# A change to a kernel

A Trainium2 kernel in Tile for eight cores. Each change is traced through the code before it is run; then its result is given, and at the end why.

## The inputs

From the reference program:

~~~python
D_MODEL = 2048
BATCH = 1
SEQ = 1024
DEPTH = 1
CHUNK = 64
EPS = 1e-6
D_A = D_MODEL // 2
A_HEADS = 8
A_DK = D_A // A_HEADS
A_DV = D_A // A_HEADS
D_B = D_MODEL // 2
CONV_W = 3
N_BRANCH = 2
IN_SIZES = (D_A, D_A, D_A, D_A, D_B, D_B, D_B, D_B)
IN_COLS = sum(IN_SIZES)
kernel_name = "hgrn2_shortconv_gated_hybrid"
_drawn_inputs = setup_float32
def setup_float32(seed: int = 0) -> dict:
    key = jax.random.key(0)
    ks = jax.random.split(key, 16)
    f32 = jnp.float32
    nrm = lambda k, shape, scale: (jax.random.normal(k, shape, f32) * scale)
    return {
        "x": nrm(ks[0], (BATCH, SEQ, D_MODEL), 1.0),
        "c": nrm(ks[1], (BATCH, D_MODEL), 1.0),
        "w_ada": nrm(ks[2], (DEPTH, D_MODEL, 3 * D_MODEL), D_MODEL ** -0.5),
        "b_ada": nrm(ks[3], (DEPTH, 3 * D_MODEL), 0.02),
        "g_pre": 1.0 + nrm(ks[4], (DEPTH, D_MODEL), 0.02),
        "w_in": nrm(ks[5], (DEPTH, D_MODEL, IN_COLS), D_MODEL ** -0.5),
        "lb_logits": nrm(ks[6], (DEPTH + 1, D_A), 0.1),
        "g_head_a": 1.0 + nrm(ks[7], (DEPTH, A_DV), 0.02),
        "conv_w": nrm(ks[8], (DEPTH, CONV_W, D_B), CONV_W ** -0.5),
        "conv_b": nrm(ks[9], (DEPTH, D_B), 0.02),
        "w_up_a": nrm(ks[10], (DEPTH, D_A, D_MODEL), D_A ** -0.5),
        "w_up_b": nrm(ks[11], (DEPTH, D_B, D_MODEL), D_B ** -0.5),
        "w_merge": nrm(ks[12], (DEPTH, D_MODEL, N_BRANCH * D_MODEL), D_MODEL ** -0.5),
        "b_merge": nrm(ks[13], (DEPTH, N_BRANCH * D_MODEL), 0.02),
        "w_o": nrm(ks[14], (DEPTH, D_MODEL, D_MODEL), D_MODEL ** -0.5),
        "g_post": 1.0 + nrm(ks[15], (DEPTH, D_MODEL), 0.02),
    }
def setup_float32(seed=0):
    import zlib
    import numpy as np
    out = dict(_drawn_inputs(seed))
    spreads = {}
    factors = {'g_pre': 3.018,
     'lb_logits': 3.998,
     'g_head_a': 64.0,
     'conv_b': 37.842,
     'b_merge': 8.0,
     'g_post': 14.766}
    for name, (base, spread) in spreads.items():
        noise = np.random.default_rng([zlib.crc32(name.encode()), seed]).standard_normal(out[name].shape)
        drawn = base * np.exp(spread * noise) if base else spread * noise
        out[name] = __import__('jax').numpy.asarray(drawn.astype(out[name].dtype))
    for name, factor in factors.items():
        out[name] = (out[name] * factor).astype(out[name].dtype)
    return out
def setup_inputs():
    return {k: jnp.asarray(v).astype(jnp.bfloat16) for k, v in setup_float32(0).items()}
~~~

## The kernel

This version passes the check below.

~~~python
from concourse import mybir
import concourse.bass as bass
from concourse.libnrt import ArmIdentity, get_fabric
from concourse.masks import make_identity
BF = mybir.dt.bfloat16
F32 = mybir.dt.float32
U16 = mybir.dt.uint16
A = mybir.AluOpType
AF = mybir.ActivationFunctionType
G = [list(range(8))]
EPS = 1e-6
D = 2048
KT = 16
def input_shard_spec():
    ax = ("core_a", "core_b", "hbm")
    return {
        "w_up_a": (None, None, ax),
        "w_up_b": (None, None, ax),
        "g_head_a": (None, None),
    }
def kernel(tc, ins, outs):
    nc = tc.nc
    out = outs[0]
    x = ins["x"][0]
    w_ada = ins["w_ada"][0]
    w_in = ins["w_in"][0]
    w_merge = ins["w_merge"][0]
    w_o = ins["w_o"][0]
    pid = nc.sync.partition_id()
    with tc.sbuf_pool(name="sb", bufs=1) as sb, tc.sbuf_pool(name="wk", bufs=1) as wk, \
            tc.psum_pool(name="ps", bufs=1) as pp:
        def slot(i, shape, name, dt=BF):
            return sb.tile(shape, dt, name=name, tag=f"t{i}")
        def big(name, shape=None, dt=F32):
            return pp.tile(shape or [128, 512], dt, name=name, tag="big", bufs=4)
        def tr(name, shape, dt):
            return pp.tile(shape, dt, name=name, tag="tr", bufs=2)
        def sc(name, shape, dt=F32):
            return pp.tile(shape, dt, name=name, tag="sc", bufs=1)
        def ob(name, shape, dt=F32):
            return pp.tile(shape, dt, name=name, tag="ob", bufs=1)
        nosync = mybir.DependencyInfo(mybir.DependencyClass.NoSync, mybir.DependencyReason.DATA)
        sync = mybir.DependencyInfo(mybir.DependencyClass.Sync, mybir.DependencyReason.DATA)
        last = {}
        def keep(key, one):
            if key in last:
                tc.add_manual_dep(one.ins, last[key].ins.name, nosync, reason="issue order")
            last[key] = one
            return one
        def ld(out, in_):
            return keep("ld", nc.sync.dma_start(out=out, in_=in_))
        def ln_exp_tables():
            tc.add_manual_dep(nc.scalar.preload_act_table_set("natural_log_exp_and_others").ins, last["act"].ins.name, nosync,
                              reason="table order")
        def act(*a, **k):
            return keep("act", nc.scalar.activation(*a, **k))
        vec = sb.tile([16, 128], BF, name="vec")
        vecb = sb.tile([16, 128], BF, name="vecb")
        vecc = sb.tile([4, 128], BF, name="vecc")
        xr = [slot(12, [128, D], "xr0"), slot(13, [128, D], "xr1"), slot(14, [128, D], "xr2"), slot(18, [128, D], "xr3")]
        nc.scalar.dma_start(out=vec[:, :], in_=ins["c"][0].rearrange("(r p) -> r p", p=128))
        for i in range(2):
            ld(xr[i][:], x[128 * i:128 * i + 128, :])
        ld(vecb[:, :], ins["g_pre"][0].rearrange("(r p) -> r p", p=128))
        ld(xr[2][0:32, :], x[256:512, :][bass.ds(pid * 32, 32), :])
        ada = [slot(j, [128, 4, 512], f"ada{j}") for j in range(4)]
        ada_v = w_ada.rearrange("(k p) e -> p k e", p=128)
        ld(ada[0][:], ada_v[:, 0:4, bass.ds(pid * 512, 512)])
        ld(vecc[:, :], ins["b_ada"][0][bass.ds(pid * 512, 512)].rearrange("(r p) -> r p", p=128))
        for j in range(1, 4):
            ld(ada[j][:], ada_v[:, 4 * j:4 * j + 4, bass.ds(pid * 512, 512)])
        for q in range(2):
            ld(xr[3][32 * q:32 * q + 32, :], x[256 * (q + 2):256 * (q + 3), :][bass.ds(pid * 32, 32), :])
        wm = [slot(8 + j, [128, 4, 2, 256], f"wm{j}") for j in range(4)]
        wm_v = w_merge.rearrange("(k p) (b e) -> p k b e", p=128, b=2)
        def after(load, event):
            tc.add_manual_dep(load.ins, event.ins.name, sync, reason="the exchange takes the DMA engines first")
            return load
        def load_wm(j, b):
            return ld(wm[j][:, :, b, :], wm_v[:, 4 * j:4 * j + 4, b, bass.ds(pid * 256, 256)])
        for j in range(2):
            load_wm(j, 0)
        vec2 = sb.tile([11, 128], BF, name="vec2")
        ld(vec2[0:2, :], ins["lb_logits"][:, bass.ds(pid * 128, 128)])
        ld(vec2[2:3, :], ins["g_head_a"][:, :])
        ld(vec2[3:6, :], ins["conv_w"][0][:, bass.ds(pid * 128, 128)])
        ld(vec2[6:7, :], ins["conv_b"][:, bass.ds(pid * 128, 128)])
        bm_src = ins["b_merge"][0].rearrange("(b c) -> b c", b=2)
        for b in range(2):
            ld(vec2[7 + 2 * b:9 + 2 * b, :], bm_src[b][bass.ds(pid * 256, 256)].rearrange("(r p) -> r p", p=128))
        ident = sb.tile([128, 128], BF, name="ident")
        make_identity(nc, ident[:])
        ones = sb.tile([128, 128], BF, name="ones")
        nc.gpsimd.memset(ones[:], 1.0)
        onef = wk.tile([128, 128], F32, name="onef", tag="b")
        nc.gpsimd.memset(onef[:], 1.0)
        eps = sb.tile([128, 1], F32, name="eps")
        nc.vector.memset(eps[:], EPS)
        def dv(one):
            return keep("dve", one)
        vps = sc("vps", [128, 16], BF)
        nc.tensor.transpose(vps[:], vec[:], ident[0:16, 0:16])
        Vc = sb.tile([128, 16], F32, name="Vc")
        dv(nc.vector.tensor_copy(Vc[:], vps[:]))
        ct_ = sb.tile([128, 16], F32, name="ct_")
        act(ct_[:], Vc[:], AF.Tanh, scale=0.5)
        ln_exp_tables()
        c2 = sb.tile([128, 16], F32, name="c2")
        dv(nc.vector.scalar_tensor_tensor(c2[:], ct_[:], 1.0, Vc[:], A.add, A.mult))
        cs = sb.tile([128, 16, 2], BF, name="cs")
        dv(nc.vector.tensor_scalar(cs[:, :, 0], c2[:], 0.5, None, A.mult))
        dv(nc.vector.scalar_tensor_tensor(cs[:, :, 1], c2[:], 0.5, cs[:, :, 0], A.mult, A.subtract))
        xT = [big(f"xT{j}", [128, 4, 256], BF) for j in range(4)]
        for i in range(2):
            for k in range(KT):
                nc.tensor.transpose(xT[k // 4][:, k % 4, 128 * i:128 * i + 128], xr[i][:, 128 * k:128 * k + 128], ident[:])
        dg = wk.tile([128, 4, 128], F32, name="dg", tag="lf")
        rps = sc("rps", [128, 352])
        Rt = wk.tile([128, 352], F32, name="Rt", tag="th")
        xR = sb.tile([128, KT, 256], F32, name="xR", tag="ys1")
        ss = [sb.tile([128, 1], F32, name=f"xss{i}") for i in range(4)]
        COL = [0, 128, 256, 288]
        ROWS = [128, 128, 32, 64]
        def sq(i):
            rows = ROWS[i]
            junk = slot(15 + i if i < 3 else 19, [128, D], f"junk{i}")
            if i != 1:
                act(junk[0:rows, :], xr[i][0:rows, :], AF.Square, accum_out=ss[i][0:rows, :])
            else:
                dv(nc.vector.scalar_tensor_tensor(junk[0:rows, :], xr[i][0:rows, :], 1.0, xr[i][0:rows, :],
                                                  A.mult, A.mult, accum_out=ss[i][0:rows, :]))
        def rstd(i):
            rows = ROWS[i]
            ln = sb.tile([128, 1], F32, name=f"xln{i}")
            act(ln[0:rows, :], ss[i][0:rows, :], AF.Ln, scale=1.0 / D, bias=eps[0:rows, :])
            rs = sb.tile([128, 1], F32, name=f"xrs{i}")
            act(rs[0:rows, :], ln[0:rows, :], AF.Exp, scale=-0.5)
            dv(nc.vector.tensor_scalar(dg[0:rows, i, 0:rows], ident[0:rows, 0:rows], rs[0:rows, 0:1], None, A.mult))
            return nc.tensor.matmul(rps[:, COL[i]:COL[i] + rows], onef[0:rows, :], dg[0:rows, i, 0:rows], start=True, stop=True,
                                    skip_group_check=True)
        xTo = [tr("xToA", [128, KT, 32], BF), tr("xToB", [128, KT, 64], BF)]
        xRo = [sb.tile([128, KT, 32], F32, name="xRoA", tag="ys0"), slot(15, [128, KT, 64], "xRoB", F32)]
        def own_t(i):
            rows = ROWS[2 + i]
            for k in range(KT):
                nc.tensor.transpose(xTo[i][:, k, :], xr[2 + i][0:rows, 128 * k:128 * k + 128], ident[0:rows, 0:rows])
        def own_r(i):
            lo, rows = COL[2 + i], ROWS[2 + i]
            dv(nc.vector.tensor_copy(Rt[:, lo:lo + rows], rps[:, lo:lo + rows]))
            dv(nc.vector.tensor_tensor(xRo[i][:], xTo[i][:], Rt[:, lo:lo + rows].unsqueeze(1).to_broadcast([128, KT, rows]),
                                       A.mult))
        sq(0)
        sq(1)
        rstd(0)
        rstd(1)
        dv(nc.vector.tensor_copy(Rt[:, 0:256], rps[:, 0:256]))
        own_t(0)
        sq(2)
        def xr_part(j):
            dv(nc.vector.tensor_tensor(xR[:, 4 * j:4 * j + 4, :], xT[j][:],
                                       Rt[:, 0:256].unsqueeze(1).to_broadcast([128, 4, 256]), A.mult))
        vpb = ob("vpb", [128, 16], BF)
        nc.tensor.transpose(vpb[:], vecb[:], ident[0:16, 0:16])
        V = sb.tile([128, 16], F32, name="V")
        dv(nc.vector.tensor_copy(V[:], vpb[:]))
        xr_part(0)
        xr_part(1)
        rstd(2)
        own_r(0)
        xr_part(2)
        xr_part(3)
        mps = ob("mps", [128, 4, 2])
        for k in range(KT):
            for c in range(4):
                nc.tensor.matmul(mps[:, c, :], ada[k // 4][:, k % 4, 128 * c:128 * c + 128], cs[:, k, :],
                                 start=(k == 0 and c == 0), stop=False, skip_group_check=True)
            if k == 0:
                for c in range(4):
                    nc.tensor.matmul(mps[:, c, 0:1], vecc[:], ident[0:4, c:c + 1], start=False, stop=False,
                                     skip_group_check=True)
        msb = sb.tile([128, 4, 2], F32, name="msb")
        keep("act", nc.scalar.copy(msb[:], mps[:]))
        mymod = sb.tile([128, 4], F32, name="mymod")
        mod_made = nc.gpsimd.tensor_tensor(mymod[:], msb[:, :, 0], msb[:, :, 1], A.add)
        mod = sb.tile([128, 8, 4], F32, name="mod")
        with tc.collective(replica_groups=G, shared_outs=[mod[:]], sems=1) as cc:
            (recv,) = cc.sems
            inc = cc.remote_dma_broadcast_einops(mod[:], mymod[:], remote_sem=recv, repeat="R p f -> S p R f")
            cc.wait_inc(recv, inc, acquire=[mod[:]])
        after(load_wm(2, 0), mod_made)
        load_wm(3, 0)
        for j in range(4):
            load_wm(j, 1)
        own_t(1)
        sq(3)
        modf = mod[:].rearrange("p r f -> p (r f)")
        gs = sb.tile([128, 16], F32, name="gs")
        dv(nc.vector.scalar_tensor_tensor(gs[:], modf[:, 16:32], 1.0, V[:], A.add, A.mult))
        hT = [sb.tile([128, 8, KT, 32], BF, name=f"hT{q}", tag=f"H{q}") for q in range(4)]
        h0v = hT[0][:].rearrange("p a b c -> p (a b c)").rearrange("p (k t) -> p k t", t=256)
        for k in range(KT):
            if k % 8 not in (1, 4, 6):
                dv(nc.vector.tensor_scalar(h0v[:, k, :], xR[:, k, :], gs[:, k:k + 1], modf[:, k:k + 1], A.mult, A.add))
            else:
                act(h0v[:, k, :], xR[:, k, :], AF.Identity, scale=gs[:, k:k + 1], bias=modf[:, k:k + 1])
        hown = sb.tile([128, 3, KT, 32], BF, name="hown", tag="xres")
        ht = sb.tile([128, KT, 32], F32, name="ht", tag="kz")
        nc.gpsimd.tensor_tensor(ht[:], xRo[0][:], gs[:].unsqueeze(2).to_broadcast([128, KT, 32]), A.mult)
        h_made = nc.gpsimd.tensor_tensor(hown[:, 0], ht[:], modf[:, 0:16].unsqueeze(2).to_broadcast([128, KT, 32]), A.add)
        rstd(3)
        own_r(1)
        for k in range(KT):
            act(hown[:, 1:3, k, :], xRo[1][:, k, :].rearrange("p (q t) -> p q t", q=2), AF.Identity,
                scale=gs[:, k:k + 1], bias=modf[:, k:k + 1])
        for qs in ((1,), (2, 3)):
            with tc.collective(replica_groups=G, shared_outs=[hT[q][:] for q in qs], sems=1) as cc:
                (recv,) = cc.sems
                inc = 0
                for q in qs:
                    inc += cc.remote_dma_broadcast_einops(hT[q][:], hown[:, q - 1], remote_sem=recv,
                                                          repeat="R p k t -> S p R k t")
                cc.wait_inc(recv, inc, acquire=[hT[q][:] for q in qs])
        def hk(q, k):
            return h0v[:, k, :] if q == 0 else hT[q][:, :, k, :]
        pm = sb.tile([128, 128], F32, name="pm")
        nc.gpsimd.memset(pm[:], 0.0)
        for s in (-96, -64, -32, 0, 32, 64, 96):
            nc.gpsimd.affine_select(out=pm[:], in_=pm[:], compare_op=A.not_equal, fill=1.0, base=s,
                                    pattern=[[-1, 128]], channel_multiplier=1)
        cmask = sb.tile([128, 4, 128], BF, name="cmask")
        nc.gpsimd.memset(cmask[:], 1.0)
        nc.gpsimd.affine_select(out=cmask[:], in_=cmask[:], compare_op=A.is_ge, fill=0.0, base=0,
                                pattern=[[0, 4], [1, 128]], channel_multiplier=-1)
        nc.gpsimd.memset(cmask[0:64, :, 64:128], 0.0)
        smask = sb.tile([128, 512], BF, name="smask")
        nc.gpsimd.memset(smask[:], 1.0)
        nc.gpsimd.memset(smask[:].rearrange("p (c t) -> p c t", t=64)[:, :, 0:1], 0.0)
        at = sb.tile([128, 4, 128], BF, name="at")
        kz = sb.tile([128, 4, 2, 128], BF, name="kz", tag="kz")
        nc.gpsimd.memset(at[:], 0.0)
        nc.gpsimd.memset(kz[:], 0.0)
        u = sb.tile([128, 2 + 1024], BF, name="u")
        nc.gpsimd.memset(u[:, 0:2], 0.0)
        SEG = [1, 2, 5, 6, 0, 3, 4, 7]
        w_in_v = w_in.rearrange("(k p) e -> p k e", p=128)
        win = {}
        def load_win(n):
            s = SEG[n]
            win[s] = slot((n + 4) % 8, [128, KT, 128], f"win{s}")
            return ld(win[s][:], w_in_v[:, :, bass.ds(pid * 128 + s * 1024, 128)])
        after(load_win(0), h_made)
        for n in range(1, 8):
            load_win(n)
        wg = [slot(18 + j, [128, 8, 256], f"wg{j}") for j in range(2)]
        for j in range(2):
            ld(wg[j][:], ada_v[:, 8 * j:8 * j + 8, bass.ds(pid * 256 + 4096, 256)])
        wu = [slot(12, [128, 8, 256], "wua"), slot(13, [128, 8, 256], "wub")]
        for b, nm in enumerate(("w_up_a", "w_up_b")):
            ld(wu[b][:], ins[nm][0].rearrange("(k p) e -> p k e", p=128))
        bg = sb.tile([128, 256], BF, name="bg")
        ld(bg[:], ins["b_ada"][:, bass.ds(pid * 256 + 4096, 256)].to_broadcast([128, 256]))
        gpo = sb.tile([128, 256], BF, name="gpo")
        ld(gpo[:], ins["g_post"][:, bass.ds(pid * 256, 256)].to_broadcast([128, 256]))
        xres = sb.tile([128, 4, 512], BF, name="xres", tag="xres")
        xq = x.rearrange("(q r) c -> r q c", q=4)
        for g in range(4):
            ld(xres[32 * g:32 * g + 32, :, :], xq[bass.ds(pid * 32, 32), :, 512 * g:512 * g + 512])
        wo_slots = [14, 16, 17, 19, 15, 18, 4, 5, 6, 7, 0, 1, 2, 3, 8, 9]
        wo = []
        def load_wo(lo, hi):
            for k in range(lo, hi):
                t = slot(wo_slots[k], [128, D], f"wo{k}")
                ld(t[:], w_o[128 * k:128 * k + 128, :])
                wo.append(t)
        ys = [sb.tile([128, 8, 2, 512], BF, name=f"ys{h}", tag=f"ys{h}") for h in range(2)]
        Sst = [sb.tile([128, 128], F32, name=f"S{i}") for i in range(2)]
        def proj(h, s, name):
            ps = big(f"{name}{h}")
            for qq in range(2):
                for k in range(KT):
                    nc.tensor.matmul(ps[:, 256 * qq:256 * qq + 256], win[s][:, k, :], hk(2 * h + qq, k),
                                     start=(k == 0), stop=(k == KT - 1))
            return ps
        def w5(name, dt=F32, tag=None):
            return wk.tile([128, 512], dt, name=name, tag=tag or name)
        def c3(ap):
            return ap.rearrange("p (c t) -> p c t", t=64)
        def merge(h):
            ps = {(b, c): big(f"mps{b}{c}") for b in range(2) for c in range(2)}
            for qq in range(2):
                for b in range(2):
                    for k in range(KT):
                        for c in range(2):
                            nc.tensor.matmul(ps[b, c][:, 256 * qq:256 * qq + 256], wm[k // 4][:, k % 4, b, 128 * c:128 * c + 128],
                                             hk(2 * h + qq, k), start=(k == 0), stop=(k == KT - 1))
                    if qq == 1:
                        for c in range(2):
                            t = wk.tile([128, 512], BF, name=f"mg{h}{b}{c}")
                            yield t, ps[b, c], b, c
        mg = {}
        def merge_tanh(h, t, ps, b, c):
            act(t[:], ps[:], AF.Tanh, scale=0.5, bias=bmh[:, 2 * b + c:2 * b + c + 1])
            mg[h, b, c] = t
        def half(h):
            fps = proj(h, 1, "f")
            th = w5("th")
            act(th[:], fps[:], AF.Tanh, scale=0.5)
            ln_exp_tables()
            ips = proj(h, 2, "i")
            lf = w5("lf")
            act(lf[:], th[:], AF.Ln, scale=h1[:, 0:1], bias=h2[:, 0:1])
            iT = w5("iT", BF)
            nc.scalar.copy(iT[:], ips[:])
            b = w5("b")
            nc.vector.tensor_tensor_scan(b[:], smask[:], lf[:], 0.0, A.mult, A.add)
            kk = w5("kk")
            nc.vector.tensor_scalar(kk[:], th[:], nh1[:, 0:1], h1[:, 0:1], A.mult, A.add)
            bm = w5("bm")
            nc.vector.tensor_tensor(c3(bm[:]), c3(b[:]), c3(b[:])[:, :, 31:32].to_broadcast([128, 8, 64]), A.subtract)
            bl = w5("bl")
            nc.vector.tensor_tensor(c3(bl[:]), c3(b[:])[:, :, 63:64].to_broadcast([128, 8, 64]), c3(b[:]), A.subtract)
            E4 = bl
            act(E4[:], bl[:], AF.Exp)
            E2 = w5("E2", tag="lf")
            act(E2[:], bm[:], AF.Exp, scale=-1.0)
            E1 = bm
            act(E1[:], bm[:], AF.Exp)
            E3 = b
            act(E3[:], b[:], AF.Exp)
            ko = w5("ko", BF)
            nc.vector.tensor_tensor(ko[:], kk[:], E4[:], A.mult)
            kr = w5("kr", BF)
            nc.vector.tensor_tensor(kr[:], kk[:], E2[:], A.mult)
            cps = proj(h, 5, "cc")
            cc_ = w5("cc_", tag="cv")
            nc.scalar.copy(cc_[:], cps[:])
            vt = tr("vt", [128, 4, 128], BF)
            for p in range(4):
                nc.tensor.transpose(vt[:, p, :], iT[:, 128 * p:128 * p + 128], ident[:])
            v = wk.tile([128, 4, 128], BF, name="v")
            nc.vector.tensor_copy(v[:], vt[:])
            vbp = proj(h, 6, "vb")
            o0 = 2 + 512 * h
            nc.vector.tensor_tensor(u[:, o0:o0 + 512], vbp[:], cc_[:], A.mult)
            kt_ = tr("kt_", [128, 4, 128], BF)
            for p in range(4):
                nc.tensor.transpose(kt_[:, p, :], ko[:, 128 * p:128 * p + 128], ident[:])
            nc.vector.tensor_copy(kz[0:64, :, 0, :], kt_[0:64])
            nc.vector.tensor_copy(kz[64:128, :, 1, :], kt_[64:128])
            cv = w5("cv")
            nc.scalar.activation(cv[:], u[:, o0:o0 + 512], AF.Identity, scale=cw[:, 2:3], bias=cw[:, 3:4])
            cv1 = cv
            nc.vector.scalar_tensor_tensor(cv1[:], u[:, o0 - 1:o0 + 511], cw[:, 1:2], cv[:], A.mult, A.add)
            cv2 = cv
            nc.vector.scalar_tensor_tensor(cv2[:], u[:, o0 - 2:o0 + 510], cw[:, 0:1], cv1[:], A.mult, A.add)
            qps = proj(h, 0, "q")
            qr = w5("qr", BF)
            nc.vector.tensor_tensor(qr[:], qps[:], E1[:], A.mult)
            qi = w5("qi", BF)
            nc.vector.tensor_tensor(qi[:], qps[:], E3[:], A.mult)
            Sb = wk.tile([128, 8, 128], BF, name="Sb")
            if h == 0:
                nc.vector.memset(Sst[0][:], 0.0)
            for g2 in range(2):
                ds = tr(f"ds{g2}", [128, 4, 128], F32)
                for c in range(4):
                    p = 2 * g2 + c // 2
                    nc.tensor.matmul(ds[:, c, :], kz[:, p, c % 2, :], v[:, p, :], start=True, stop=True)
                for c in range(4):
                    n = 4 * g2 + c
                    cur, nxt = Sst[n % 2], Sst[(n + 1) % 2]
                    if not (h == 0 and n == 0):
                        nc.scalar.copy(Sb[:, n, :], cur[:])
                    nc.vector.scalar_tensor_tensor(nxt[:], cur[:], E3[:, 64 * n + 63:64 * n + 64], ds[:, c, :], A.mult, A.add)
            zps = proj(h, 3, "z")
            tz = w5("tz")
            act(tz[:], zps[:], AF.Tanh, scale=0.5)
            zs = tz
            nc.vector.scalar_tensor_tensor(zs[:], tz[:], 1.0, zps[:], A.add, A.mult)
            scp = sc("scp", [128, 4, 128])
            for p in range(4):
                nc.tensor.matmul(scp[:, p, :], kr[:, 128 * p:128 * p + 128], qr[:, 128 * p:128 * p + 128], start=True, stop=True)
            nc.vector.copy_predicated(at[:], cmask[:].bitcast(U16), scp[:])
            bps = proj(h, 4, "bb")
            cb = cv2
            nc.vector.tensor_tensor(cb[:], bps[:], cv2[:], A.mult)
            op = ob("op", [128, 512])
            for p in range(4):
                first = h == 0 and p == 0
                nc.tensor.matmul(op[:, 128 * p:128 * p + 128], v[:, p, :], at[:, p, :], start=True, stop=False,
                                 skip_group_check=True)
                for e in range(2):
                    n = 2 * p + e
                    if first and e == 0:
                        continue
                    nc.tensor.matmul(op[:, 64 * n:64 * n + 64], Sb[:, n, :], qi[:, 64 * n:64 * n + 64], start=False,
                                     stop=True, skip_group_check=True)
            o2 = w5("o2", BF, tag="iT")
            nc.scalar.activation(o2[:], op[:], AF.Square)
            zbp = proj(h, 7, "zb")
            y = wk.tile([128, 2, 512], BF, name="y")
            tzb = w5("tzb")
            act(tzb[:], zbp[:], AF.Tanh, scale=0.5)
            ssp = sc("ssp", [128, 512])
            nc.tensor.matmul(ssp[:], ones[:], o2[:], start=True, stop=True)
            ln_exp_tables()
            ln = w5("rs")
            act(ln[:], ssp[:], AF.Ln, scale=1.0 / 128, bias=eps[:, 0:1])
            zbs = tzb
            nc.vector.scalar_tensor_tensor(zbs[:], tzb[:], 1.0, zbp[:], A.add, A.mult)
            rs = ln
            act(rs[:], ln[:], AF.Exp, scale=-0.5)
            nc.vector.tensor_tensor(y[:, 1, :], cb[:], zbs[:], A.mult)
            on = rs
            nc.vector.scalar_tensor_tensor(on[:], op[:], gh[:, 0:1], rs[:], A.mult, A.mult)
            nc.vector.tensor_tensor(y[:, 0, :], on[:], zs[:], A.mult)
            with tc.collective(replica_groups=G, shared_outs=[ys[h][:]], sems=1) as cc:
                (recv,) = cc.sems
                inc = cc.remote_dma_broadcast_einops(ys[h][:], y[:], remote_sem=recv, repeat="R p b t -> S p R b t")
                cc.wait_inc(recv, inc, acquire=[ys[h][:]])
        held = list(merge(0))
        vps2 = sc("vps2", [128, 11], BF)
        nc.tensor.transpose(vps2[:], vec2[:], ident[0:11, 0:11])
        V2 = sb.tile([128, 11], F32, name="V2")
        dv(nc.vector.tensor_copy(V2[:], vps2[:]))
        lbd = sb.tile([128, 1], F32, name="lbd")
        dv(nc.vector.tensor_tensor(lbd[:], V2[:, 0:1], V2[:, 1:2], A.subtract))
        lbt = sb.tile([128, 1], F32, name="lbt")
        bmh = sb.tile([128, 4], F32, name="bmh")
        dv(nc.vector.tensor_scalar(bmh[:], V2[:, 7:11], 0.5, None, A.mult))
        for one in held:
            merge_tanh(0, *one)
        act(lbt[:], lbd[:], AF.Tanh, scale=0.5)
        h1 = sb.tile([128, 1], F32, name="h1")
        dv(nc.vector.tensor_scalar(h1[:], lbt[:], -0.25, 0.25, A.mult, A.add))
        nh1 = sb.tile([128, 1], F32, name="nh1")
        dv(nc.vector.tensor_scalar(nh1[:], lbt[:], 0.25, -0.25, A.mult, A.add))
        h2 = sb.tile([128, 1], F32, name="h2")
        dv(nc.vector.tensor_scalar(h2[:], lbt[:], 0.25, 0.75, A.mult, A.add))
        gh = sb.tile([128, 1], F32, name="gh")
        dv(nc.vector.tensor_scalar(gh[:], V2[:, 2:3], 0.5, None, A.mult))
        cw = sb.tile([128, 4], F32, name="cw")
        dv(nc.vector.tensor_scalar(cw[:], V2[:, 3:7], 0.5, None, A.mult))
        half(0)
        csb = wk.tile([128, KT, 32], BF, name="csb", tag="qr")
        nc.vector.tensor_copy(csb[:], cs[:, :, 0:1].to_broadcast([128, KT, 32]))
        gps = big("gps", [128, 256])
        for k in range(KT):
            g = k % 4
            nc.tensor.matmul(gps[32 * g:32 * g + 32, :], csb[:, k, :], wg[k // 8][:, k % 8, :], start=(k < 4), stop=(k >= 12),
                             tile_position=(0, 32 * g))
        gsum = wk.tile([128, 256], F32, name="gsum", tag="kk")
        nc.scalar.copy(gsum[:], gps[:])
        gpt = big("gpt", [128, 256])
        nc.tensor.matmul(gpt[:], pm[:], gsum[:], start=True, stop=True)
        ga = wk.tile([128, 256], F32, name="ga", tag="tz")
        nc.vector.tensor_tensor(ga[:], gpt[:], bg[:], A.add)
        gb = wk.tile([128, 256], BF, name="gb", tag="tzb")
        nc.vector.scalar_tensor_tensor(gb[:], ga[:], 0.5, gpo[:], A.mult, A.mult)
        gall = slot(18, [128, 8, 256], "gall")
        with tc.collective(replica_groups=G, shared_outs=[gall[:]], sems=1) as cc:
            (recv,) = cc.sems
            inc = cc.remote_dma_broadcast_einops(gall[:], gb[:], remote_sem=recv, repeat="R p f -> S p R f")
            cc.wait_inc(recv, inc, acquire=[gall[:]])
        gp = sb.tile([128, 512], BF, name="gp")
        gallf = gall[:].rearrange("p r f -> p (r f)")
        for g in range(4):
            nc.vector.tensor_copy(gp[32 * g:32 * g + 32, :], gallf[32 * g:32 * g + 32, 512 * g:512 * g + 512])
        load_wo(0, 6)
        half(1)
        load_wo(6, 14)
        for one in merge(1):
            merge_tanh(1, *one)
        load_wo(14, 16)
        rr = [sb.tile([128, 8, 2, 32], BF, name=f"rr{q}") for q in range(4)]
        for h in range(2):
            for qq in range(2):
                q = 2 * h + qq
                mt = wk.tile([128, 8, 2, 32], BF, name="mt", tag=("qr", "qi", "y", "Sb")[q])
                for c in range(2):
                    part = []
                    for b in range(2):
                        ps = big("ups", [128, 256])
                        for k in range(8):
                            nc.tensor.matmul(ps[:], wu[b][:, k, 128 * c:128 * c + 128], ys[h][:, k, b, 256 * qq:256 * qq + 256],
                                             start=(k == 0), stop=(k == 7))
                        t = wk.tile([128, 256], F32, name=f"pp{b}", tag=("kk", "bl")[b])
                        nc.vector.scalar_tensor_tensor(t[:], mg[h, b, c][:, 256 * qq:256 * qq + 256], 1.0, ps[:], A.add, A.mult)
                        part.append(t)
                    nc.vector.tensor_tensor(mt[:, :, c, :], part[0][:].rearrange("p (s t) -> p s t", t=32),
                                            part[1][:].rearrange("p (s t) -> p s t", t=32), A.add)
                with tc.collective(replica_groups=G, shared_outs=[rr[q][:]], sems=1) as cc:
                    (recv,) = cc.sems
                    inc = cc.remote_dma_broadcast_einops(rr[q][:], mt[:], remote_sem=recv, rearrange="R p S c t -> S p R c t")
                    cc.wait_inc(recv, inc, acquire=[rr[q][:]])
        ln_exp_tables()
        place = {ArmIdentity(k, n=128).logical: ArmIdentity(k, n=128).pa for k in range(128)}
        fabric = get_fabric()
        def to_first(cc, recv, rv, q):
            for arm in tc.SwitchCoreId([mybir.EngineType.Pool, mybir.EngineType.SP], n=128):
                rank = arm.logical % 8
                first = place[arm.logical - rank]
                def mask(pa_):
                    return fabric.get_dma_mask(pa_.rid, int(pa_.se_id), first.rid, int(first.se_id))
                if rank == 0 and q == 0:
                    cc.wait_entry_barrier(synchronizes=[])
                if rank != 0:
                    cc.remote_dma(rv[:, rank, :], rv[:, 0, :], remote_sem=recv, pid=first.pnc, routing_id=first.rid,
                                  dma_engine_mask=mask(arm.pa))
                if rank == 0:
                    cc.wait_inc(recv, sum(bin(mask(place[arm.logical + r])).count("1") for r in range(1, 8)),
                                acquire=[rv[:, 1:8, :]])
                    for g in range(4):
                        nc.sync.dma_start(
                            out=out[0, 256 * q:256 * q + 256, 512 * g:512 * g + 512].rearrange("(r t) c -> t r c", t=32),
                            in_=rv[32 * g:32 * g + 32, :, :])
        def wproj(q, ps, lo, hi):
            for k in range(lo, hi):
                for g in range(4):
                    one = nc.tensor.matmul(ps[32 * g:32 * g + 32, :], rr[q][:, k // 2, k % 2, :],
                                           wo[k][:, 512 * g:512 * g + 512],
                                           start=(k == 0), stop=(k == KT - 1), tile_position=(0, 32 * g))
            return one
        def finish(q, ps, behind):
            jk = w5("jk", BF, tag="iT")
            ss = wk.tile([128, 1], F32, name="oss")
            nc.scalar.activation(jk[:], ps[:], AF.Square, accum_out=ss[:])
            pg = w5("pg", tag=("th", "lf")[q % 2])
            nc.vector.tensor_tensor(pg[:], ps[:], gp[:], A.mult)
            tot = sc("tot", [128, 1])
            mm = nc.tensor.matmul(tot[:], pm[:], ss[:], start=True, stop=True)
            if behind is not None:
                tc.add_manual_dep(mm.ins, behind.ins.name, nosync, reason="issue order")
            ln = wk.tile([128, 1], F32, name="oln")
            act(ln[:], tot[:], AF.Ln, scale=0.25 / D, bias=eps[:, 0:1])
            rs = wk.tile([128, 1], F32, name="ors")
            act(rs[:], ln[:], AF.Exp, scale=-0.5)
            nc.vector.scalar_tensor_tensor(rvs[q][:, 0, :], pg[:], rs[:, 0:1], xres[:, q, :], A.mult, A.add)
            to_first(cc, cc.sems[q], rvs[q], q)
        rvs = [sb.tile([128, 8, 512], BF, name=f"rv{q}", tag=f"H{q}") for q in range(4)]
        with tc.collective(replica_groups=G, shared_outs=[rv[:] for rv in rvs], sems=4) as cc:
            held = None
            for q in range(4):
                ps = big("wps")
                one = wproj(q, ps, 0, 6)
                if held is not None:
                    finish(q - 1, held, one)
                wproj(q, ps, 6, KT)
                held = ps
            finish(3, held, None)
~~~

## The check

Each version is built for the chip and then run in the instruction-level simulator with its race detector on. The run must end, and the outputs must be finite and agree with the reference within bounds. A version can fail by a data race, a semaphore race, a deadlock, NaN or inf, wrong values, a read of memory that it has not written, or a refusal by the build. The simulator fills memory that was never written with NaN and refuses most reads of bytes that still belong to an earlier tile. Tile gives a tile its slot at its first write; tiles of one tag take their slots in the order in which the code first writes them, while other ready work may be reordered; a deadlock over slots is found when the kernel is built. The race detector takes semaphore waits and drains, with what follows from them, as order. Queue order serves between TensorE's matmuls and transposes, except in the row-tile case below; on another engine it does not order a compute instruction's write after an earlier compute instruction's read, whatever the distance. It also counts as data races, when nothing orders them, two engines on one PSUM bank and 32-partition quadrant, reads included; two matmuls from different row tiles of one tiling mode into one bank and quadrant; and two Pool instructions in which different Q7 cores both read or both write the same 16 partitions, the cores being counted from each operand's start partition. A wait on an engine's compute instruction covers its earlier compute instructions. Most reads of SBUF or PSUM bytes last written under another tensor's name are refused, padding included.

## Change 1, to the kernel above

~~~diff
--- before.py
+++ after.py
@@ -54,6 +54,7 @@
                               reason="table order")
         def act(*a, **k):
             return keep("act", nc.scalar.activation(*a, **k))
+        last["act"] = nc.scalar.preload_act_table_set("natural_log_exp_and_others")
         vec = sb.tile([16, 128], BF, name="vec")
         vecb = sb.tile([16, 128], BF, name="vecb")
         vecc = sb.tile([4, 128], BF, name="vecc")
@@ -102,14 +103,17 @@
         nc.tensor.transpose(vps[:], vec[:], ident[0:16, 0:16])
         Vc = sb.tile([128, 16], F32, name="Vc")
         dv(nc.vector.tensor_copy(Vc[:], vps[:]))
-        ct_ = sb.tile([128, 16], F32, name="ct_")
-        act(ct_[:], Vc[:], AF.Tanh, scale=0.5)
-        ln_exp_tables()
+        ce = sb.tile([128, 16], F32, name="ce")
+        act(ce[:], Vc[:], AF.Exp, scale=-1.0)
+        cd = sb.tile([128, 16], F32, name="cd")
+        dv(nc.vector.tensor_scalar(cd[:], ce[:], 1.0, None, A.add))
+        cr = sb.tile([128, 16], F32, name="cr")
+        dv(nc.vector.reciprocal(cr[:], cd[:]))
+        cs = sb.tile([128, 16, 2], BF, name="cs")
+        dv(nc.vector.tensor_tensor(cs[:, :, 0], cr[:], Vc[:], A.mult))
         c2 = sb.tile([128, 16], F32, name="c2")
-        dv(nc.vector.scalar_tensor_tensor(c2[:], ct_[:], 1.0, Vc[:], A.add, A.mult))
-        cs = sb.tile([128, 16, 2], BF, name="cs")
-        dv(nc.vector.tensor_scalar(cs[:, :, 0], c2[:], 0.5, None, A.mult))
-        dv(nc.vector.scalar_tensor_tensor(cs[:, :, 1], c2[:], 0.5, cs[:, :, 0], A.mult, A.subtract))
+        dv(nc.vector.tensor_tensor(c2[:], cr[:], Vc[:], A.mult))
+        dv(nc.vector.tensor_tensor(cs[:, :, 1], c2[:], cs[:, :, 0], A.subtract))
         xT = [big(f"xT{j}", [128, 4, 256], BF) for j in range(4)]
         for i in range(2):
             for k in range(KT):
@@ -183,16 +187,18 @@
         mymod = sb.tile([128, 4], F32, name="mymod")
         mod_made = nc.gpsimd.tensor_tensor(mymod[:], msb[:, :, 0], msb[:, :, 1], A.add)
         mod = sb.tile([128, 8, 4], F32, name="mod")
-        with tc.collective(replica_groups=G, shared_outs=[mod[:]], sems=1) as cc:
-            (recv,) = cc.sems
-            inc = cc.remote_dma_broadcast_einops(mod[:], mymod[:], remote_sem=recv, repeat="R p f -> S p R f")
-            cc.wait_inc(recv, inc, acquire=[mod[:]])
+        with tc.collective(replica_groups=G, shared_outs=[mod[:]], sems=2) as mc:
+            recv, sent = mc.sems
+            inc = mc.remote_dma_broadcast_einops(mod[:], mymod[:], remote_sem=recv, repeat="R p f -> S p R f", local_sem=sent)
+            mc.wait_inc(recv, inc, acquire=[mod[:]])
         after(load_wm(2, 0), mod_made)
         load_wm(3, 0)
         for j in range(4):
             load_wm(j, 1)
-        own_t(1)
         sq(3)
+        warm = tr("warm", [128, 512], F32)
+        for _ in range(12):
+            nc.tensor.matmul(warm[:], ident[:], ada[3][:, 3, :], start=True, stop=True)
         modf = mod[:].rearrange("p r f -> p (r f)")
         gs = sb.tile([128, 16], F32, name="gs")
         dv(nc.vector.scalar_tensor_tensor(gs[:], modf[:, 16:32], 1.0, V[:], A.add, A.mult))
@@ -207,12 +213,15 @@
         ht = sb.tile([128, KT, 32], F32, name="ht", tag="kz")
         nc.gpsimd.tensor_tensor(ht[:], xRo[0][:], gs[:].unsqueeze(2).to_broadcast([128, KT, 32]), A.mult)
         h_made = nc.gpsimd.tensor_tensor(hown[:, 0], ht[:], modf[:, 0:16].unsqueeze(2).to_broadcast([128, KT, 32]), A.add)
-        rstd(3)
-        own_r(1)
-        for k in range(KT):
-            act(hown[:, 1:3, k, :], xRo[1][:, k, :].rearrange("p (q t) -> p q t", q=2), AF.Identity,
-                scale=gs[:, k:k + 1], bias=modf[:, k:k + 1])
-        for qs in ((1,), (2, 3)):
+        mc.wait_inc(sent, nc.gpsimd.remote_dma_broadcast_local_sem_inc, acquire_for_writing=[mymod[:]], block_collective=True)
+        def later():
+            own_t(1)
+            rstd(3)
+            own_r(1)
+            for k in range(KT):
+                act(hown[:, 1:3, k, :], xRo[1][:, k, :].rearrange("p (q t) -> p q t", q=2), AF.Identity,
+                    scale=gs[:, k:k + 1], bias=modf[:, k:k + 1])
+        def send_h(qs):
             with tc.collective(replica_groups=G, shared_outs=[hT[q][:] for q in qs], sems=1) as cc:
                 (recv,) = cc.sems
                 inc = 0
@@ -220,6 +229,7 @@
                     inc += cc.remote_dma_broadcast_einops(hT[q][:], hown[:, q - 1], remote_sem=recv,
                                                           repeat="R p k t -> S p R k t")
                 cc.wait_inc(recv, inc, acquire=[hT[q][:] for q in qs])
+        send_h((1,))
         def hk(q, k):
             return h0v[:, k, :] if q == 0 else hT[q][:, :, k, :]
         pm = sb.tile([128, 128], F32, name="pm")
@@ -285,7 +295,7 @@
             return wk.tile([128, 512], dt, name=name, tag=tag or name)
         def c3(ap):
             return ap.rearrange("p (c t) -> p c t", t=64)
-        def merge(h):
+        def merge(h, hook=None):
             ps = {(b, c): big(f"mps{b}{c}") for b in range(2) for c in range(2)}
             for qq in range(2):
                 for b in range(2):
@@ -293,6 +303,8 @@
                         for c in range(2):
                             nc.tensor.matmul(ps[b, c][:, 256 * qq:256 * qq + 256], wm[k // 4][:, k % 4, b, 128 * c:128 * c + 128],
                                              hk(2 * h + qq, k), start=(k == 0), stop=(k == KT - 1))
+                    if hook is not None and qq == 0 and b == 0:
+                        hook()
                     if qq == 1:
                         for c in range(2):
                             t = wk.tile([128, 512], BF, name=f"mg{h}{b}{c}")
@@ -301,12 +313,14 @@
         def merge_tanh(h, t, ps, b, c):
             act(t[:], ps[:], AF.Tanh, scale=0.5, bias=bmh[:, 2 * b + c:2 * b + c + 1])
             mg[h, b, c] = t
-        def half(h):
+        def half(h, hook=None):
             fps = proj(h, 1, "f")
             th = w5("th")
             act(th[:], fps[:], AF.Tanh, scale=0.5)
             ln_exp_tables()
             ips = proj(h, 2, "i")
+            if hook is not None:
+                hook()
             lf = w5("lf")
             act(lf[:], th[:], AF.Ln, scale=h1[:, 0:1], bias=h2[:, 0:1])
             iT = w5("iT", BF)
@@ -418,7 +432,8 @@
                 (recv,) = cc.sems
                 inc = cc.remote_dma_broadcast_einops(ys[h][:], y[:], remote_sem=recv, repeat="R p b t -> S p R b t")
                 cc.wait_inc(recv, inc, acquire=[ys[h][:]])
-        held = list(merge(0))
+        held = list(merge(0, later))
+        send_h((2, 3))
         vps2 = sc("vps2", [128, 11], BF)
         nc.tensor.transpose(vps2[:], vec2[:], ident[0:11, 0:11])
         V2 = sb.tile([128, 11], F32, name="V2")
@@ -451,23 +466,24 @@
                              tile_position=(0, 32 * g))
         gsum = wk.tile([128, 256], F32, name="gsum", tag="kk")
         nc.scalar.copy(gsum[:], gps[:])
-        gpt = big("gpt", [128, 256])
-        nc.tensor.matmul(gpt[:], pm[:], gsum[:], start=True, stop=True)
-        ga = wk.tile([128, 256], F32, name="ga", tag="tz")
-        nc.vector.tensor_tensor(ga[:], gpt[:], bg[:], A.add)
-        gb = wk.tile([128, 256], BF, name="gb", tag="tzb")
-        nc.vector.scalar_tensor_tensor(gb[:], ga[:], 0.5, gpo[:], A.mult, A.mult)
-        gall = slot(18, [128, 8, 256], "gall")
-        with tc.collective(replica_groups=G, shared_outs=[gall[:]], sems=1) as cc:
-            (recv,) = cc.sems
-            inc = cc.remote_dma_broadcast_einops(gall[:], gb[:], remote_sem=recv, repeat="R p f -> S p R f")
-            cc.wait_inc(recv, inc, acquire=[gall[:]])
         gp = sb.tile([128, 512], BF, name="gp")
-        gallf = gall[:].rearrange("p r f -> p (r f)")
-        for g in range(4):
-            nc.vector.tensor_copy(gp[32 * g:32 * g + 32, :], gallf[32 * g:32 * g + 32, 512 * g:512 * g + 512])
+        def gate2():
+            gpt = big("gpt", [128, 256])
+            nc.tensor.matmul(gpt[:], pm[:], gsum[:], start=True, stop=True)
+            ga = wk.tile([128, 256], F32, name="ga", tag="tz")
+            nc.vector.tensor_tensor(ga[:], gpt[:], bg[:], A.add)
+            gb = wk.tile([128, 256], BF, name="gb", tag="tzb")
+            nc.vector.scalar_tensor_tensor(gb[:], ga[:], 0.5, gpo[:], A.mult, A.mult)
+            gall = slot(18, [128, 8, 256], "gall")
+            with tc.collective(replica_groups=G, shared_outs=[gall[:]], sems=1) as cc:
+                (recv,) = cc.sems
+                inc = cc.remote_dma_broadcast_einops(gall[:], gb[:], remote_sem=recv, repeat="R p f -> S p R f")
+                cc.wait_inc(recv, inc, acquire=[gall[:]])
+            gallf = gall[:].rearrange("p r f -> p (r f)")
+            for g in range(4):
+                nc.vector.tensor_copy(gp[32 * g:32 * g + 32, :], gallf[32 * g:32 * g + 32, 512 * g:512 * g + 512])
         load_wo(0, 6)
-        half(1)
+        half(1, gate2)
         load_wo(6, 14)
         for one in merge(1):
             merge_tanh(1, *one)
@@ -524,7 +540,7 @@
         def finish(q, ps, behind):
             jk = w5("jk", BF, tag="iT")
             ss = wk.tile([128, 1], F32, name="oss")
-            nc.scalar.activation(jk[:], ps[:], AF.Square, accum_out=ss[:])
+            act(jk[:], ps[:], AF.Square, accum_out=ss[:])
             pg = w5("pg", tag=("th", "lf")[q % 2])
             nc.vector.tensor_tensor(pg[:], ps[:], gp[:], A.mult)
             tot = sc("tot", [128, 1])
~~~

### Trace

1. Hunks in order.
 - `last["act"]` is seeded by a table preload.
 - The `c` path becomes Exp, add, reciprocal and multiply (`ce`, `cd`, `cr`, `cs`, `c2`), all small SBUF tiles.
 - The `mod` collective gets `sems=2`, with a `sent` semaphore. `own_t(1)` is taken out there, and 12 matmuls go into `warm` (tag `tr`).
 - A late `mc.wait_inc(sent, ...)` is added. `own_t(1)`, `rstd(3)`, `own_r(1)` and the `hown[:, 1:3]` writes move into `later()`. The sends become `send_h`.
 - `merge` and `half` take hooks. `merge(0, later)` runs before `send_h((2, 3))`.
 - The second part of the gate becomes `gate2`: `gpt` (tag `big`), `ga` (`tz`), `gb` (`tzb`), `gall` (`t18`), `gp`. It runs inside `half(1, gate2)`, after `load_wo(0, 6)`.
 - The Square in `finish` goes through `act`.

2. The `c` path. `ce = exp(-c)`, `cd = 1 + ce`, `cr = 1/cd`, `cs[...,0] = bf16(c*sigmoid(c))`, and `cs[...,1]` is the residue of the fp32 product. The old path gave `0.5*c*(1+tanh(c/2))`, the same function. With c of unit scale, `exp(-c)` stays far from overflow. The Trainium skill's ScalarE page sends reciprocal to VectorE, and that is where it goes. All of it is SBUF, and each tile is written before it is read. This closes.

3. The `warm` tile. It is [128,512] fp32, 2048 bytes, one bank. Tag `tr` has two slots, first written in the order `xToA`, `warm`, `xToB`, `vt`. Is `xToB` displaced? `xRo`/`xTo` are only named early; `xToB` is first written in `own_t(1)`, now after `warm`, and takes the slot that `xToA` gave up after `own_r(0)`. The operands are `ident` and `ada[3][:, 3, :]`, 512 columns, loaded long before. `win[7]` in `t3` comes later in the code and waits for these reads. No problem here.

4. The `mc` semaphores. `recv` is waited on inside the context, `sent` after it, by `mc.wait_inc(..., block_collective=True)`. What the builder does with a wait after the context has ended is not shown in the printed lines. `mymod` is never rewritten, so no data hazard hangs on it.

5. `later()` against tiles loaded before it in the code. `xr[3]` sits in `t18`, and `wg[0]` is also `slot(18)`, with its load written before `later()` runs. `own_t(1)` reads `xr[3]` inside `merge(0)`, after the first 32 matmuls. So the `wg[0]` load must wait for `own_t(1)`. Does `own_t(1)` wait for anything behind that load in the `ld` chain? It needs `xr[3]`, `ident`, a `tr` slot, and, if PE takes them in code order, the `wm` matmuls of branch 0. The `wm` loads and all the `win` loads are ahead of `wg[0]`. No cycle.

6. The same question for tag `xres`: `hown` holds it until `send_h((2, 3))` has read `hown[:, 1]` and `hown[:, 2]`. The `xres` loads are written earlier in the code than that read, so they wait, and the `wo` loads behind them wait too. `send_h((2, 3))` needs `own_r(1)`, `gs` and `modf`, none of which comes from those loads. `rps` (tag `sc`) is last read in `own_r(1)`, before `vps2` takes the bank. `xRoB` in `t15` comes after `junk0` and before `wo4`. These close.

7. `gate2` and its other tags. `gsum` (tag `kk`) is read by the `gpt` matmul in the hook, and `kk` of `half(1)` is written after the hook. `ga` in `tz` lies between the `tz` tiles of the two halves. At the hook `fps1`, `ips1` and `gpt` need three of the four `big` slots. All of this is in order.

8. `gall` in `t18`. The passing order was `wg[0]`, `gall`, `wo[5]`. Now `load_wo(0, 6)` runs first: `wo_slots[0..5] = 14, 16, 17, 19, 15, 18`, so k = 5 writes `wo5` into `t18`. Only then does `half(1, gate2)` reach `gall = slot(18, ...)`. The tag has one slot (`bufs=1`), and the first writes go in code order: `xr3`, `wg0`, `wo5`, `gall`. So `gall` can only get the slot once `wo5` is released. When is that? `wo5` is read by `wproj(q, ps, 0, 6)` at k = 5 for q = 0, 1, 2 and 3. The last read is in `wproj(3, ps, 0, 6)`.

9. Can `wproj(3, ps, 0, 6)` run without `gall`? Followed backwards:
 - It reads `rr[3]`, filled by the collective that sends `mt` of q = 3.
 - That `mt` comes from matmuls on `ys[1]`.
 - `ys[1]` is filled by the broadcast of `y` in `half(1)`.
 - `y[:, 1, :]` is `cb * zbs`, where `zbs = tzb`, written by `act(tzb[:], zbp[:], AF.Tanh, scale=0.5)`.
 - `tzb` of `half(1)` uses tag `tzb`, pool `wk`, `bufs=1`.
 - The tile before it in that tag is `gb`, written in `gate2`, earlier in the code of `half(1)`.
 - `gb` is released only after its readers, and its reader is `cc.remote_dma_broadcast_einops(gall[:], gb[:], ...)`.
 - That broadcast writes `gall`, which needs `t18`.

10. The chain is closed: `gall` slot → release of `wo5` → `wproj(3)` → `rr[3]` → `ys[1]` → `y` → `tzb` → release of `gb` → broadcast into `gall` → `gall` slot. Could reordering break it? If the scheduler moved the `ys[1]` collective ahead of the `gall` collective, `tzb` would still lack its slot. If `gall` were written before `wo5`, the cycle would go, but tiles of one tag take their first writes in code order, so that is excluded. A second edge lies in `finish`: `pg` needs `gp`, which is copied from `gall`.

11. The Square through `act` adds issue order only: Square(q) after Exp(q-1). Exp(q-1) needs `tot` of q-1, whose matmul is placed behind `wproj(q, ps, 0, 6)`, and Square(q) needs all of `wps` q, which is written after that. In itself this adds no cycle.

12. Weighing. Step 10 is a slot cycle that holds on every schedule and involves no data values, so it should be met while the kernel is built, before any simulated access. The unseen part is the late `mc.wait_inc`, which the printed lines leave open and on which the slot cycle of step 10 does not rest. The forecast is a deadlock over tag `t18`, between `wo5` and `gall`.

Verdict before the run: it deadlocks (chance of passing: 3 in 100).

### Result

The version deadlocked.

~~~text
concourse.bass_interp.DeadlockException: Deadlock detected!
Tile gall_1166 (needed by I-1167, InstRemoteDMABroadcastHostgenTriggerAnt from kernel.py::478) is waiting for a slot of tag 't18' of pool 'sb' (bufs=1); all of that tag's slots are held by wo5_1089.
Tile tzb_1472 (needed by I-1473, InstActivation from kernel.py::56) is waiting for a slot of tag 'tzb' (without tag= or offset=, a tile's tag is its name) of pool 'wk' (bufs=1); all of that tag's slots are held by gb_1164.
Tile wo14_1644 (needed by I-1645, InstDMACopy from kernel.py::51) is waiting for a slot of tag 't8' of pool 'sb' (bufs=1); all of that tag's slots are held by wm0_129.
Tile mps11_1507 (needed by I-1541, InstMatmult from kernel.py::304) is waiting for a slot of tag 'big' of pool 'ps' (bufs=4); all of that tag's slots are held by mps00_1504, mps01_1505, mps10_1506, zb1_1438.
If the tiles on a line above must be live at the same time, raise bufs= for their tag or give some of them another tag.
Core 0, ins I-1169, InstRemoteDMABroadcastHostgenTriggerAnt from kernel.py::480 deadlocked waiting for instruction I-1167, InstRemoteDMABroadcastHostgenTriggerAnt from kernel.py::478 to complete in instruction I-1169
Core 0, ins I-1170, InstRemoteWaitInc from kernel.py::481 deadlocked waiting for instruction I-1169, InstRemoteDMABroadcastHostgenTriggerAnt from kernel.py::480 to complete in instruction I-1170
Core 0, ins I-1170, InstRemoteWaitInc from kernel.py::481 deadlocked waiting for instruction I-1167, InstRemoteDMABroadcastHostgenTriggerAnt from kernel.py::478 to start in instruction I-1170
Core 0, ins I-1171, InstTensorCopy from kernel.py::484 deadlocked waiting for instruction I-1170, InstRemoteWaitInc from kernel.py::481 to complete in instruction I-1171
Core 0, ins I-1172, InstTensorCopy from kernel.py::484 deadlocked waiting for instruction I-1170, InstRemoteWaitInc from kernel.py::481 to complete in instruction I-1172
[cut]
~~~

## Trying a fix

Steps 8 to 10 hold: `gall_1166` waits for 't18' held by `wo5_1089`, while `tzb_1472` waits for `gb_1164`, whose broadcast I-1169 waits for I-1167. Loading k = 5 after `gate2` restores `wg0`, `gall`, `wo5`; the `wo14` and `mps11` lines follow from the stall.

~~~diff
--- before.py
+++ after.py
@@ -483,7 +483,7 @@
             for g in range(4):
                 nc.vector.tensor_copy(gp[32 * g:32 * g + 32, :], gallf[32 * g:32 * g + 32, 512 * g:512 * g + 512])
-        load_wo(0, 6)
+        load_wo(0, 5)
         half(1, gate2)
-        load_wo(6, 14)
+        load_wo(5, 14)
         for one in merge(1):
             merge_tanh(1, *one)
~~~

`gall` now waits only for `wg0`, and `wo5` only for the copies into `gp`, so `gb`, `tzb`, `zb1` and then `mps11` and `wo14` get their turns. All sixteen `wo` tiles still load in index order, and no space is added. The other slots' orders keep to the trace. The remaining risk is the late `mc.wait_inc` on `sent`, whose semaphore outlives its context in the code; a race there would have been hidden so far. A pass is more likely. Chance of passing: 82 in 100.

The patched version passed the check.

The run confirms that first writes in the order `wg0`, `gall`, `wo5` break the circle, and it showed no race at the late `mc.wait_inc`; the patched version was not run on a chip. The patch cures the fault for the check, and gives up issuing the `wo5` load before `half(1)`. "`wo5` only for the copies into `gp`" holds for the slot: in the `ld` chain `wo5` also comes behind `wo4`.

## Why change 1 failed

The rule that decides the case is Tile's: tiles of one tag are first written in code order, as "The check" states, and a one-slot tag passes on only when its present tile is released. Before the change, the `gall` exchange stood ahead of `load_wo(0, 6)`, so `gall` waited only for the release of `wg0`, and nothing that `half(1)` makes was needed first.

On a chip. The build stops while the instructions are being ordered, so no program exists and nothing reaches a chip.

The trace in hindsight. The forecast was right, and steps 8 to 10 decided it. Step 3 gave the order `xToA`, `warm`, `xToB` in `tr`, which the code bears out. Step 4 left the late `mc.wait_inc` open: with `block_collective=True` it runs as a Pool wait that holds this collective's later sends, signals and waits. The patched version keeps it, so the doubt is settled for the check. Steps 5, 6 and 7 closed the turn from `xr3` to `wg0` in `t18` and the tags `xres`, `t15` and `big`, among others, by reading order; the patched version keeps those lines too.

To carry over. When a block that first writes a tile of a one-slot tag is moved later, list every first write in that tag in code order, and check that the tile now ahead of it can be released without anything that the moved block produces and without any slot that its tiles must first give up, as `gb` had to give up `tzb` here.
